# A change to a kernel

A Trainium2 kernel in Tile. Each change is traced through the code before it is run; then its result is given, and at the end why.

## The inputs

From the reference program:

~~~python
D_MODEL = 1024
BATCH = 1
SEQ = 2048
DEPTH = 1
CTX_LEN = 256
GRID_W = 64
HG_HEADS = 8
HG_HEAD_DIM = 128
HG_WIDTH = HG_HEADS * HG_HEAD_DIM
CONV_GROUPS = 8
CONV_WIDTH = 1024
CONV_K = 3
MIX_WIDTH = HG_WIDTH + CONV_WIDTH
HG_COLS = 5 * HG_WIDTH
CONV_COLS = 4 * CONV_WIDTH
IN_COLS = HG_COLS + CONV_COLS
CHUNK = 64
EPS = 1e-6
kernel_name = 'hymba_hgrn2_shortconv_prefix_dit'
_drawn_inputs = setup_inputs
def setup_inputs(seed: int = 0) -> dict:
    key = jax.random.key(seed)
    ks = jax.random.split(key, 13)
    f32 = jnp.float32
    x = jax.random.normal(ks[0], (BATCH, SEQ, D_MODEL), f32)
    c = jax.random.normal(ks[1], (BATCH, D_MODEL), f32)
    ctx = jax.random.normal(ks[2], (BATCH, CTX_LEN, D_MODEL), f32)
    c_ctx = jax.random.normal(ks[3], (D_MODEL,), f32)
    norm_w = 1.0 + 0.02 * jax.random.normal(ks[4], (DEPTH, D_MODEL), f32)
    w_ada = 0.5 * D_MODEL ** -0.5 * jax.random.normal(ks[5], (DEPTH, D_MODEL, 3 * D_MODEL), f32)
    b_ada = 0.02 * jax.random.normal(ks[6], (DEPTH, 3 * D_MODEL), f32)
    w_in = D_MODEL ** -0.5 * jax.random.normal(ks[7], (DEPTH, D_MODEL, IN_COLS), f32)
    hg_lb_logits = 0.1 * jax.random.normal(ks[8], (2, DEPTH + 1, HG_WIDTH), f32)
    hg_onorm_w = 1.0 + 0.02 * jax.random.normal(ks[9], (DEPTH, HG_HEAD_DIM), f32)
    conv_w = CONV_K ** -0.5 * jax.random.normal(ks[10], (DEPTH, CONV_K, CONV_WIDTH), f32)
    w_out = MIX_WIDTH ** -0.5 * jax.random.normal(ks[11], (DEPTH, MIX_WIDTH, D_MODEL), f32)
    final_norm_w = 1.0 + 0.02 * jax.random.normal(ks[12], (D_MODEL,), f32)
    return {'x': x, 'c': c, 'ctx': ctx, 'c_ctx': c_ctx, 'norm_w': norm_w, 'w_ada': w_ada,
            'b_ada': b_ada, 'w_in': w_in, 'hg_lb_logits': hg_lb_logits, 'hg_onorm_w': hg_onorm_w,
            'conv_w': conv_w, 'w_out': w_out, 'final_norm_w': final_norm_w}
def setup_inputs(seed=0):
    import zlib
    import numpy as np
    out = dict(_drawn_inputs(seed))
    spreads = {}
    factors = {'ctx': 64.0,
     'c_ctx': 64.0,
     'norm_w': 6.53,
     'b_ada': 2.905,
     'hg_lb_logits': 33.684,
     'hg_onorm_w': 64.0,
     'final_norm_w': 8.357}
    for name, (base, spread) in spreads.items():
        noise = np.random.default_rng([zlib.crc32(name.encode()), seed]).standard_normal(out[name].shape)
        drawn = base * np.exp(spread * noise) if base else spread * noise
        out[name] = __import__('jax').numpy.asarray(drawn.astype(out[name].dtype))
    for name, factor in factors.items():
        out[name] = (out[name] * factor).astype(out[name].dtype)
    return out
~~~

## The kernel

This version passes the check below. Parts that the changes do not touch are left out, as marked.

~~~python
from contextlib import ExitStack
import numpy as np
import concourse.bass as bass
import concourse.tile as tile
from concourse import mybir
from concourse._compat import with_exitstack
F32 = mybir.dt.float32
F16 = mybir.dt.float16
BF16 = mybir.dt.bfloat16
I32 = mybir.dt.int32
U8 = mybir.dt.uint8
AF = mybir.ActivationFunctionType
# ... lines 13 to 18 left out
SEQ = 2048
CTX = 256
NT = SEQ + CTX
GW = 512
NG = SEQ // GW
NCH = GW // P
HK = KT // 2
HW = GW // 2
# ... lines 27 to 38 left out
PACE = {"load": 0.0, "square": 0.22, "norm": 2.51, "turn": 9.58, "late": 4.0, "c_first": 1.5,
        "c_levels": 4.27, "c_keys": 0.85, "c_states": 0.31, "values": 0.65, "begin": 1.0, "levels": 1.55, "held": 1.1,
        "level5": 2.6, "level6": 1.14, "keys": 1.0, "states": 2.0, "out": 0.53, "states2": 1.14,
        "out2": 1.0, "scale": 0.73, "turn_y": 0.54, "rstd": 0.63, "pause": 2.78}
def paced(weight, fn):
    return PACE.get(weight, weight), fn
# ... lines 45 to 47 left out
def hybrid_layer(ctx: ExitStack, tc, x, cx, w_ada, b_ada, w_in, w_out, fnorm_w, small_d, masks, ident_d, sel_d, out):
    nc = tc.nc
    V, S, G, PE, SY = nc.vector, nc.scalar, nc.gpsimd, nc.tensor, nc.sync
    cp = ctx.enter_context(tc.tile_pool(name="cp", bufs=1))
    sp = ctx.enter_context(tc.tile_pool(name="sp", bufs=8))
    wp = ctx.enter_context(tc.tile_pool(name="wp", bufs=4))
    rp = ctx.enter_context(tc.tile_pool(name="rp", bufs=10))
    scg = tc.tile_pool(name="scp", bufs=2, side="right")
    scp = scg.__enter__()
# ... lines 57 to 61 left out
    pm = ctx.enter_context(tc.tile_pool(name="pm", bufs=1, space=PSUM))
# ... lines 63 to 66 left out
    Hr = [{r: dp.tile([P, HK, 2, len(r), HW], F16, name=f"Hd{g}{r[0]}", tag=f"Hd{g}{r[0]}") for r in ROWS}
          for g in range(NG)]
    Hd = [{o: Hr[g][r][:, :, :, i] for r in ROWS for i, o in enumerate(r)} for g in range(NG)]
    Xd = dp.tile([P, KT, GW], F32, name="Xd", tag="Xd")
    Gd = [dp.tile([P, SEQ], F32, name=f"Gd{hd}", tag=f"Gd{hd}") for hd in range(HEADS)]
    yT = [dp.tile([P, 2 * HEADS, GW], F32, name=f"yT{g}", tag=f"yT{g}") for g in range(NG)]
    turn_bank = [0]
    def bank(i, nm):
        return pm.tile([P, 512], F32, tag=f"m{i}", name=nm)
# ... lines 76 to 79 left out
    def ring(nm):
        return rp.tile([P, GW], F32, tag="ring", name=nm)
    def q_tile(nm):
        return qp.tile([P, 2, GW], F32, tag="Q", name=nm, bufs=6)
    def f_tile(nm):
        return scp.tile([P, 2, GW], F32, tag="f", name=nm)
    def k_tile(nm):
        return scp.tile([P, 2, GW], F32, tag="K", name=nm)
# ... lines 88 to 91 left out
    def stage_tile(nm):
        return wp.tile([P, D], F32, tag="stage", name=nm, bufs=4)
# ... lines 94 to 97 left out
    def rsqrt(ss, n, inv_n, nm):
# ... lines 99 to 104 left out
        for _ in range(3):
# ... lines 106 to 109 left out
    def pow2_scale(rs, nm, keep=False, room=0, rb=None):
        ps = px_t(f"ss_{nm}")
        if rb is None:
# ... lines 113 to 115 left out
        if keep:
            st = cp.tile([P, 4], F32, name=f"sc_{nm}")
        else:
            st = sp.tile([P, 4], F32, tag="scale", name=f"sc_{nm}", bufs=12)
        sti = st.bitcast(I32)
# ... lines 121 to 123 left out
        return st
    def split(st, src, hi, lo):
        S.activation(hi, src, AF.Copy, scale=st[:, 0:1])
        V.scalar_tensor_tensor(lo, src, st[:, 0:1], hi, ALU.mult, ALU.subtract)
    small = cp.tile([P, sum(SMALL.values())], F32, name="small")
    SY.dma_start(small, small_d)
    par, at = {}, 0
# ... lines 131 to 147 left out
    def wa_hop(nm):
        return hp.tile([P, D], F32, tag="hop", name=nm)
    def modulate(between, vq):
        pada = pa_t("pada")
        homes = [f_tile, k_tile, f_tile, k_tile, q_tile, q_tile] + [wa_hop] * 4
# ... lines 153 to 197 left out
    def norm_group(ntile, src, row0, m, nm, first_ops=None, space=q_tile, direct=None):
# ... lines 199 to 201 left out
        before = None if first_ops is not None else "x0" if m else f"x{row0 // GW - 1}"
# ... lines 203 to 212 left out
        def scaled():
            rstd = rsqrt(ssq[:, :ntile], ntile, 1.0 / D, nm)
            for i in range(ntile):
                if i % 2 and first_ops is None:
# ... lines 217 to 225 left out
        def raw(k, space=pa_t):
            pt = transposed(k, space)
            raws[k] = ring(f"h32_{nm}{k}")
            if k % 2 and space is pa_t:
# ... lines 230 to 244 left out
        def cast(eng, hi, src):
            if eng is G:
# ... lines 247 to 257 left out
        def store2(ops, k, row, eng):
            n2 = len(ops)
# ... lines 260 to 265 left out
            pair = hp.tile([P, 2, n2, HW], F16, tag="pair", name=f"hp{ops[0]}_{nm}{k}", bufs=4)
# ... lines 267 to 269 left out
            g = row0 // GW
            if n2 == 2:
# ... lines 272 to 274 left out
        def turn(k):
# ... lines 276 to 283 left out
            if first_ops is not None:
# ... lines 285 to 294 left out
        def combine(k, a, b, whole):
            b11, b12, b21, b22 = a[:, :HW], a[:, HW:], b[:, :HW], b[:, HW:]
            t = ring(f"ht_{nm}{k}")
            t1, t2 = t[:, :HW], t[:, HW:]
            V.tensor_tensor(t1, b12, b11, ALU.subtract)
            V.tensor_tensor(t2, b22, t1, ALU.subtract)
# ... lines 301 to 307 left out
            V.tensor_tensor(b21, b21, t2, ALU.subtract)
            store2(("T4",), k, b21, G)
        return ([paced("load", lambda i=i: load(i)) for i in range(ntile)],
                [paced("square", lambda i=i: square(i)) for i in range(ntile)] + [paced("norm", norm)],
                [paced("turn", lambda k=k: turn(k)) for k in range(HK)],
                [paced("late", lambda k=k: late_turn(k)) for k in range(HK)],
# ... lines 314 to 316 left out
    def finish_w(w, nm):
        w.sx = sp.tile([P, 2], F32, tag="sx", name=f"sx_{nm}", bufs=10)
        for m in range(2):
            V.tensor_tensor(w.sx[:, m:m + 1], w.st[:, 1:2], hsc[m][:, 1:2], ALU.mult)
# ... lines 321 to 323 left out
    def load_pair(col0, col1, nm, own=False, a21_at=None):
        w = W()
        stage, rs = [], []
        for i, c0 in enumerate((col0, col1)):
            sg_ = wp.tile([P, KT, P], F32, tag="stage", name=f"ws_{nm}{i}", bufs=4)
# ... lines 329 to 340 left out
        def begin():
            w.st = pow2_scale(None, nm, rb=rs[2])
# ... lines 343 to 354 left out
            if a21_at is not None:
                w.ops["A21"] = a21_at
                split(w.st, a21, *a21_at)
        def whole():
            split(w.st, stage[0], t["a"][0], t["a"][1])
            V.tensor_tensor(a21, a11, a21, ALU.subtract)
        def part(name, src):
            return lambda: split(w.st, src(), *w.ops[name])
# ... lines 363 to 367 left out
        w.rest = [lambda: behind(lambda: sizes(0)), lambda: behind(lambda: sizes(1))] + [lambda: None] * gap
        w.rest += [begin, whole, part("S1", lambda: t["s1"]), sum_a, part("A22", lambda: a22),
# ... lines 370 to 412 left out
    def tot7_tile(nm):
        return qp.tile([P, 2 * NCH], F32, tag="tot7", name=nm, bufs=12)
    class Seg:
        def __init__(s, hd, tok0, n, m, nm):
            s.hd, s.tok0, s.n, s.m, s.nm = hd, tok0, n, m, nm
            s.small = n < GW
            s.f = s.K = None
        def open_gates(s):
            if s.f is None:
# ... lines 422 to 458 left out
        def query_end(s):
            s.Q = q_tile(f"Q_{s.nm}")
# ... lines 461 to 471 left out
        def start_levels(s):
            s.tot = ring(f"tot_{s.nm}") if s.small else scp.tile([P, 2 * GW], F32, tag="tot", name=f"tot_{s.nm}",
# ... lines 474 to 483 left out
        def mixed(s, lev):
            B = 1 << lev
            n = s.n
            s.km = scp.tile([P, GW], F32, tag="km", name=f"km{lev}_{s.nm}", bufs=3)
            S.activation(sub(s.km, 0, [[2 * B, n // (2 * B)], [B, 2], [1, B]]), mix(s.K, n, B, n // (2 * B)), AF.Copy)
        def held(s, lev):
            B = 1 << lev
            n = s.n
            qm = scp.tile([P, GW], F32, tag="qm", name=f"qm{lev}_{s.nm}", bufs=1)
# ... lines 493 to 502 left out
        def levels(s, lev):
# ... lines 504 to 506 left out
            pt = pa_t(f"A{lev}_{s.nm}")
            for i in range(2):
                for ch in range(NCH):
# ... lines 510 to 515 left out
            at = [pt[:, i * P:(i + 1) * P].rearrange("p (c t) -> p c t", c=NCH) for i in range(2)]
            if lev == 0:
                s.Ac = scp.tile([P, NCH, SB], F32, tag="Ac", name=f"Ac_{s.nm}")
                S.activation(s.Ac, at[0], AF.Copy)
            for i in range(2) if lev else (1,):
                V.copy_predicated(s.Ac, sub(mask, (lev - 1 + i) * SB, [[0, NCH], [1, SB]]), at[i])
        def level5(s):
            n = s.n
            s.pt = pa_t(f"A5_{s.nm}")
            for ch in range(NCH):
# ... lines 526 to 532 left out
        def level6(s):
            n = s.n
            for ch in range(NCH):
# ... lines 536 to 543 left out
            A3 = s.A.rearrange("p (c t) -> p c t", c=NCH)
# ... lines 545 to 569 left out
    def context_steps(h):
        s = h.ctx
        def states():
            h.S = []
            for i in range(2):
                pt = s.outer(i)
                st = new_state(f"s0_{s.nm}{i}")
                c0, c1 = order(i, 2)
                S.activation(st, pt[:, c0 * P:(c0 + 1) * P], AF.Copy)
                V.scalar_tensor_tensor(st, st, s.decay(i, c1), pt[:, c1 * P:(c1 + 1) * P], ALU.mult, ALU.add)
                h.S.append(st)
# ... lines 581 to 584 left out
        return [paced("c_first", first), paced("c_levels", lambda: s.level_ctx(range(3, NLEV))), paced("c_keys", s.key_turn),
                paced("c_states", states)]
    def scan_steps(h, s):
        prim = h.prim
        def states():
# ... lines 590 to 592 left out
            for ch in order(prim, NCH):
                s.Ss.append(Sp)
                Sn = new_state(f"S_{s.nm}_{ch}")
# ... lines 596 to 599 left out
            s.Ts = scp.tile([P, GW], F32, tag="Tsec", name=f"Ts_{s.nm}", bufs=5)
            S.activation(s.Ts, psec, AF.Copy)
        def outp():
            po = px_t(f"o_{s.nm}")
            qo = (1 - prim) * GW
            for ch, Sp in zip(order(prim, NCH), s.Ss):
# ... lines 606 to 608 left out
            s.o = s.qf[:, qo:qo + GW]
            S.activation(s.o, po, AF.Copy)
        return ([paced("values", s.value_turn), paced("begin", s.begin_levels)]
                + [paced("levels", lambda: s.levels(0)), paced("held", lambda: s.held(1)),
                   paced("levels", lambda: s.levels(2)), paced("held", lambda: s.held(3)),
                   paced("levels", lambda: s.levels(4))]
                + [paced("level5", s.level5), paced("level6", s.level6), paced("keys", s.key_turn), paced("states", states),
                   paced("out", outp)])
    ymax = cp.tile([P, 3 * HEADS, NG], F32, name="ymax")
# ... lines 618 to 620 left out
    def second_steps(h, j):
        s = h.segs[-1 - j]
        sec = 1 - h.prim
        qs = (1 - sec) * GW
        def states():
# ... lines 626 to 629 left out
            for ch in order(sec, NCH):
                s.Zs.append(Sp)
                if not (j == NG - 1 and ch == order(sec, NCH)[-1]):
                    Sn = new_state(f"Z_{s.nm}_{ch}")
# ... lines 634 to 636 left out
        def outp():
            po = px_t(f"o2_{s.nm}")
            for ch, Sp in zip(order(sec, NCH), s.Zs):
                PE.matmul(po[:, ch * P:(ch + 1) * P], s.qf[:, qs + ch * P: qs + (ch + 1) * P], Sp, start=True, stop=True)
            V.tensor_tensor(s.o, s.o, po, ALU.add)
            for ch in range(NCH):
                S.activation(junk[:, :P], s.o[:, ch * P:(ch + 1) * P], AF.Square,
                             accum_out=h.ssq[:, j * NCH + ch:j * NCH + ch + 1])
        return [paced("states2", states), paced("out2", outp)]
    def head_rstd(h):
        h.rstd = rsqrt(h.ssq, 16, 1.0 / P, f"o{h.hd}")
    def out_gates(h1, h2, g, w):
        z = [ring(f"z{h_.hd}_{g}") for h_ in (h1, h2)]
        gs = slice(g * GW, (g + 1) * GW)
        def end(i, h_):
            r = ring(f"zs{h_.hd}_{g}")
# ... lines 653 to 662 left out
    def y_steps(h, j):
        s = h.segs[-1 - j]
        def scale():
            s.sg = qp.tile([P, GW], F32, tag="sg", name=f"sg_{s.nm}", bufs=2)
            SY.dma_start(s.sg, Gd[h.hd][:, s.tok0:s.tok0 + GW])
            for ch in range(NCH):
                sl = slice(ch * P, (ch + 1) * P)
                S.activation(s.o[:, sl], s.o[:, sl], AF.Copy, scale=h.rstd[:, j * NCH + ch:j * NCH + ch + 1])
        def turn():
            pt = px_t(f"oT_{s.nm}")
            for ch in range(NCH):
# ... lines 674 to 677 left out
            put_y(h.hd, s.tok0 // GW, y)
        return [paced("scale", scale), paced("turn_y", turn)]
    class Conv:
        def __init__(s, b, groups):
            s.b, s.groups, s.nm = b, groups, f"{b}_{groups[0]}"
            s.n = HW * len(groups)
            s.cv = [None, None]
        def new(s, nm):
            return ring(f"{nm}_{s.nm}")[:, :s.n]
# ... lines 687 to 743 left out
    def seven(left, right, nk, n, nm, tick, sx, tmp, done, c11, c12, c21, c22):
# ... lines 745 to 754 left out
        def keep(ps, nm_):
            r = tmp(f"{nm_}_{nm}")
# ... lines 757 to 795 left out
    def load_C(pool, tp, names):
        for o in names:
            C[tp][o] = pool.tile([P, HK, 2, GW], F16, name=f"C{tp}{o}")
# ... lines 799 to 810 left out
    def settle(w):
        while w.rest:
            w.rest.pop(0)()
# ... lines 814 to 816 left out
    def wo_scan(k):
        for j in range(2):
            half = hp.tile([P, GW], F32, tag="pair", name=f"wos{k}{j}", bufs=4)
            SY.dma_start(half, w_out[0, k * P:(k + 1) * P, j * GW:(j + 1) * GW])
            S.activation(junk[:, :GW], half, AF.Abs, accum_out=late.rs[:, 2 * k + j:2 * k + j + 1])
# ... lines 822 to 826 left out
    Wd = {o: dp.tile([P, 2, KT, GW], F16, name=f"Wd{o}", tag=f"Wd{o}") for o in OPS}
    def wo_steps(k):
        t = {}
        def store(op, src):
            pair = rp.tile([P, 2, GW], F16, tag="ring", name=f"wp{op}_{k}")
            split(late.sc, src, pair[:, 0], pair[:, 1])
            SY.dma_start(Wd[op][:, :, k, :], pair)
        def one():
            for i in range(2):
                r = ext.op.tile([P, D], F32, tag="row", name=f"wo{i}_{k}", bufs=2)
                SY.dma_start(r, w_out[0, (k + i * KT) * P:(k + i * KT + 1) * P, :])
                t[i + 1, 1], t[i + 1, 2] = r[:, :GW], r[:, GW:]
# ... lines 839 to 849 left out
        return [paced(1.0, f_) for f_ in (one, two, lambda: store("T1", t["t1"]), three, lambda: store("T3", t[2, 2]),
# ... lines 851 to 859 left out
    Gr = dp.tile([P, GW], F32, name="Gr", tag="Gr")
    def gate_sums():
        pg, wa = [], {}
        def load(k):
            wa[k] = flat(q_tile(f"wg{k}"))
# ... lines 865 to 881 left out
        return [paced(1.0, f_) for f_ in steps_ + [rows]]
    def gate_steps():
# ... lines 884 to 899 left out
        return [paced(0.0, rows), paced(3.0, lambda: None), paced(1.0, end)]
# ... lines 901 to 907 left out
    def out_prep(t):
# ... lines 909 to 912 left out
        def load():
# ... lines 914 to 916 left out
            for i in ("11", "12", "21", "22"):
                if i == "12":
                    A[i] = wp.tile([P, KT, P], F32, tag="e", name=f"y{i}_{nm}", bufs=2)
                else:
                    A[i] = wp.tile([P, KT, P], F32, tag="stage", name=f"y{i}_{nm}", bufs=4)
# ... lines 922 to 924 left out
        def put(name, src):
            pool, x_ = (wp, "w") if nput[0] % 6 > 1 else (ext.op, "o")
            nput[0] += 1
            ops[name] = [pool.tile([P, KT, P], F16, tag=f"{x_}{y}", name=f"{y}{name}_{nm}", bufs=4 if x_ == "w" else 2)
# ... lines 929 to 956 left out
    for hd in range(HEADS):
# ... lines 958 to 961 left out
        for i, g in enumerate(order(h.prim, NG)):
            s = Seg(hd, g * GW, GW, 0, f"{hd}_{g}")
# ... lines 964 to 974 left out
    stretch = [("head", hd, i) for hd in range(HEADS) for i in range(NG)]
    stretch += [("conv", 0, g) for g in range(NG)]
# ... lines 977 to 979 left out
    for wi, (kind, a, i) in enumerate(stretch):
        units, chain, extra = [], [], []
        if kind == "head":
            h = heads[a]
            sg_, c_ = h.segs[i], h.ctx
            g = sg_.tok0 // GW
            zk, vk = z_key(h), v_key(h)
            if wi == 0:
                units += [(zk, "plain", 1, lambda ps, w, s_=sg_: s_.gate_in(0, ps, w)),
                          (zk, "plain", 2, lambda ps, w, s_=sg_: s_.gate_in(1, ps, w)),
                          (vk, "plain", 1, sg_.value_in), (vk, "plain", 2, sg_.query_in),
                          (zk, "ctx", 1, lambda ps, w, c_=c_: c_.gate_in(0, ps, w)),
                          (zk, "ctx", 2, lambda ps, w, c_=c_: c_.gate_in(1, ps, w)), (vk, "ctx", 1, c_.value_in)]
            else:
                units.append((zk, "head", g, sg_.gates))
                if i == 0:
                    units += [(zk, "ctx", 1, lambda ps, w, c_=c_: c_.gate_in(0, ps, w)),
                              (zk, "ctx", 2, lambda ps, w, c_=c_: c_.gate_in(1, ps, w))]
                units.append((vk, "head", g, sg_.values))
                if i == 0:
                    units.append((vk, "ctx", 1, c_.value_in))
            if (i % 2 == 1) if a > 1 else (a == 0 and i > 0) or (a == 1 and i == 3):
                units.append(gate_unit(h, g))
            if i == 1:
                chain += context_steps(h)
        else:
            cvx = Conv(a, [i] if kind == "conv" else [2 * i, 2 * i + 1])
            c0 = cv0 + a * P
            g = i
            units.append((wkey(c0 + 2 * 1024, c0), kind, i, cvx.first))
            units.append((wkey(c0 + 1024, c0 + 3 * 1024), kind, i, cvx.second))
        group_of.append(g if kind != "pair" else None)
        if wi > 0 and stretch[wi - 1][0] == "head":
            _, pa_h, pi = stretch[wi - 1]
            chain += scan_steps(heads[pa_h], heads[pa_h].segs[pi])
        prev = None
        if kind == "head" and a:
            prev = heads[a - 1]
        elif kind == "conv":
            prev = tail
        if prev is not None:
            if i == 1:
                for j in range(NG):
                    extra += second_steps(prev, j)
                extra.append(paced("rstd", lambda prev=prev: head_rstd(prev)))
            elif i == 2:
                extra += y_steps(prev, 0)
                if prev is tail:
                    extra += y_steps(prev, 1)
            elif i == 3:
                extra += y_steps(prev, 1) if prev is not tail else y_steps(prev, 3)
                extra += y_steps(prev, 2)
        older = None
        if i == 0 and a >= 2 and kind == "head":
            older = heads[a - 2]
        if i == 0 and kind == "conv":
            older = heads[-2]
        if older is not None:
            extra += y_steps(older, 3)
        if kind == "head" and a >= 6:
            n = (a - 6) * NG + i
            extra += [paced(0.2, lambda k=k: wo_scan(k)) for k in (2 * n, 2 * n + 1)]
        if kind == "pair":
            n = (a - 1) * 2 + i
            if n == 0:
                extra.append(paced(1.0, wo_scale))
            elif n < 9:
                rest = [paced(8.0, lambda: None)]
                extra += wo_steps(n - 1) + rest if i else rest + wo_steps(n - 1)
            elif n == 10:
                extra += gate_steps()
            elif n == 13:
                extra += [paced(w_, put_next) for w_ in (0.35, 0.35, 0.15, 0.15)]
        windows.append((units, chain, extra))
    uses = [u[0] for units, _, _ in windows for u in units]
    last = {wk: i for i, wk in enumerate(uses)}
    todo = [[], []]
    for wk in dict.fromkeys(uses):
        todo[wk[2]].append(wk)
    ws = {}
    ahead, loaded = [], []
    def load(own):
        wk = todo[own].pop(0)
        ws[wk] = load_pair(wk[0], wk[1], f"p{wk[0] // P}", own, extra_a21.pop(0) if extra_a21 and not own else None)
# ... lines 1064 to 1070 stand in the diff
            flush()
            w = ahead.pop() if ahead and not own else load(own)
            if wait:
                w.rest.append(load_ahead)
                deferred.append([wait, w])
                load_ahead()
            else:
                settle(w)
    hop = {}
    queue = []
    freed = [0]
    taken = [0]
    ready = [0]
    for wi, g in enumerate(group_of):
        if g is not None and wi > 1 and g != group_of[wi - 1]:
            queue += [(wi, g, o) for o in OPS]
    def prefetch():
        while queue and taken[0] < freed[0] + HOPS and queue[0][1] <= ready[0]:
            wi_, g_, o = queue.pop(0)
            t = hop_tile(f"hop{wi_}{o}")
            SY.dma_start(t, Hd[g_][o])
            hop.setdefault(wi_, {})[o] = t
            taken[0] += 1
    own1 = {}
    x1_norm = norm_group(NCH, x, GW, 0, "x1", None, stage_tile, own1)
    plain = [hp.tile([P, 2, 2, GW], F16, tag="hop", name=f"hop0_{i}") for i in range(KT // 2)]
    a21_ = hop_tile("a21")
    extra_a21 = [[a21_[:, :, hl, i * P:(i + 1) * P] for hl in range(2)] for i in range(2)]
    taken[0] = HOPS
    first = norm_group(NCH, x, 0, 0, "x0", plain)
    for _, st in first[0]:
        st()
    cond()
    SY.dma_start(ident, ident_d)
    for _, st in first[1]:
        st()
    small_params()
    next_w(0)
    pada = modulate(lambda k: first[4][k]() if k < KT - 2 else None, lambda: next_w(0))
    ctx_norm = norm_group(2, cx, 0, 1, "c")
    for _, st in ctx_norm[0] + x1_norm[0]:
        st()
    turned = modulate_end(pada)
    for k in (KT - 2, KT - 1):
        follow(turned, first[4][k])
    affine(0, 7)
# ... lines 1117 to 1123 stand in the diff
    hop[1] = own1
    def store_own():
        for o in OPS:
            SY.dma_start(Hd[1][o], own1[o])
    def store_first():
        for o in ("B11", "B21", "B22"):
            r, half = int(o[1]) - 1, int(o[2]) - 1
            for i in range(HK // 2):
                SY.dma_start(Hd[0][o][:, 2 * i:2 * i + 2],
                             plain[r * HK // 2 + i][:, :, :, half * HW:(half + 1) * HW])
    def set_ready(g):
# ... lines 1135 to 1140 stand in the diff
        for o, steps in enumerate((a, b)):
            sum_ = sum(w_ for w_, _ in steps)
            at = 0.0
            for n_, (w_, fn_) in enumerate(steps):
                out_.append((at / sum_ if sum_ else 0.0, o, n_, fn_))
                at += w_
        return [(at, fn_) for at, _, _, fn_ in sorted(out_, key=lambda e: e[:3])]
    def cost(u):
        return {"head": 7 * HK, "conv": 7 * HK, "ctx": KT, "plain": 2 * KT, "pair": 14 * HK}[u[1]]
    ui = 0
    def run(wi, units, steps):
        nonlocal ui
        total = sum(cost(u) for u in units) - (0 if units[-1][1] in ("ctx", "plain") else cost(units[-1]) // 7)
        pace = [0, 0]
        def tick(weight):
            pace[0] += weight
            for d_ in deferred:
                d_[0] -= 1
            while deferred and not deferred[0][1].rest:
                deferred.pop(0)
            if deferred and deferred[0][0] <= 0:
                deferred[0][1].rest.pop(0)()
            while not pending and pace[1] < len(steps) and steps[pace[1]][0] * total <= pace[0]:
                steps[pace[1]][1]()
                pace[1] += 1
        gw = wi
        while gw and group_of[gw] is not None and group_of[gw] == group_of[gw - 1]:
            gw -= 1
        turnover = wi + 1 < len(group_of) and group_of[wi + 1] != group_of[wi]
        for un, (wk, kind, i, fn) in enumerate(units):
            w = ws[wk]
            settle(w)
            if not hasattr(w, "sx"):
                finish_w(w, f"w{ui}")
            final = turnover and kind != "ctx" and all(u[1] == "ctx" for u in units[un + 1:])
            def retire(wk=wk, at=ui):
                if last[wk] == at:
                    next_w(wk[2], 4)
            if kind == "ctx":
                finish_unit()
                ps = bank(turn_bank[0], f"u{ui}")[:, :CTX]
                turn_bank[0] = 1 - turn_bank[0]
                for k in range(KT):
                    op, kk = w.ops[(("A11", "A12"), ("S1", "A22"))[i - 1][k // HK]], k % HK
                    r = k // HK * i
                    PE.matmul(ps, op[0][:, kk], hc[:, r, 0, kk], start=k == 0, stop=False)
                    PE.matmul(ps, op[0][:, kk], hc[:, r, 1, kk], start=False, stop=False)
                    PE.matmul(ps, op[1][:, kk], hc[:, r, 0, kk], start=False, stop=k == KT - 1)
                    tick(1)
                fn(ps, w)
                retire()
            elif kind == "plain":
                ps = bank(turn_bank[0], f"u{ui}")
                turn_bank[0] = 1 - turn_bank[0]
                for half in range(2):
                    hs = slice(half * HW, (half + 1) * HW)
                    for k in range(KT):
                        op, kk = w.ops[f"A{i}{k // HK + 1}"], k % HK
                        r = [plain[k // 2][:, k % 2, hl, hs] for hl in range(2)]
                        PE.matmul(ps[:, hs], op[0][:, kk], r[0], start=k == 0, stop=False)
                        PE.matmul(ps[:, hs], op[0][:, kk], r[1], start=False, stop=False)
                        PE.matmul(ps[:, hs], op[1][:, kk], r[0], start=False, stop=k == KT - 1)
                        tick(1)
                fn(ps, w)
                retire()
            elif kind == "pair":
                def pair_step(o, last_unit=ui == len(uses) - 1):
                    tick(2)
                    if o and last_unit and o != OPS[6]:
                        load_wo(7 + OPS.index(o), 8 + OPS.index(o))
                seven(w.ops.get, lambda o, hl, k, i=i: C[i][o][:, k, hl, :], HK, GW, f"{ui}", pair_step,
                      w.sx[:, 0:1], ring, retire, *fn(w))
            else:
                def step(o, final=final):
                    tick(1)
                    if o and final and (wi > 1 or OPS.index(o) < 4):
                        freed[0] += 1
                        prefetch()
                seven(w.ops.get, lambda o, hl, k: hop[gw][o][:, k, hl, :], HK, HW, f"{ui}", step,
                      w.sx[:, 0:1], u_tile, retire, *fn(w))
            ui += 1
        while pace[1] < len(steps):
            steps[pace[1]][1]()
            pace[1] += 1
        if wi == 0:
            freed[0] += 5
        if group_of[wi] is not None:
            prefetch()
    for wi, (units, chain, extra) in enumerate(windows):
        if wi < NG - 1:
            n1 = x_norm[wi + 1]
            n2 = x_norm[wi + 2] if wi + 2 < NG else None
            ready_ = [paced(0.0, lambda g=wi + 1: set_ready(g))]
            early = (ctx_norm[1] + ctx_norm[2] + n1[1] if wi == 0 else []) + n1[2] + ready_
            if wi == 0:
                more_params()
                early.insert(0, paced(0.1, store_first))
                early += [paced(0.1, lambda: next_w(1, 6))]
            if wi == 1:
                store_own()
# ... lines 1241 to 1249 stand in the diff
        if wi == NG - 1:
            extra = extra + gate_sums()
        if wi >= NG:
            ready[0] = NG
        run(wi, units, merge_steps(chain, extra))
        if stretch[wi] == ("conv", 0, 1):
            close_scan()
        elif stretch[wi] == ("conv", 0, 3):
            afterwards.append(close_heads)
        elif stretch[wi] == ("pair", 7, 0):
            load_wo(0, 6)
            afterwards.append(lambda: load_wo(6, 7))
        elif stretch[wi] == ("pair", 7, 1):
            afterwards.append(lambda: load_wo(13, 14))
    def out_pair(t, tick):
        g = t // 2
        nm = f"o{t}"
        ops = opsd[t]
        xt, ssq = [], []
        for m in range(2):
            r0 = (2 * t + m) * P
            xt.append([ext.op.tile([P, GW], F32, tag="xt", name=f"x{m}{j}_{nm}", bufs=4) for j in range(2)])
            for j in range(2):
                SY.dma_start(xt[m][j], x[0, r0:r0 + P, j * 512:(j + 1) * 512])
            ssq.append(sp.tile([P, 16], F32, tag="ssq", name=f"fssq{m}_{nm}", bufs=4))
        def add(m, j, r):
            V.tensor_tensor(xt[m][j], xt[m][j], r, ALU.add)
            S.activation(junk[:, :512], xt[m][j], AF.Square, accum_out=ssq[m][:, j:j + 1])
        def block(m, j):
            def evac(put):
                r = ring(f"r{m}{j}_{nm}")
                put(r)
                V.tensor_tensor(r, r, late.gate[:, j * 512:(j + 1) * 512], ALU.mult)
                add(m, j, r)
                if t == NP_ - 1 and (m, j) == (1, 1):
                    G.tensor_tensor(xt[m][j], xt[m][j], late.fw[:, 512:], ALU.mult)
            return evac
        def end(m):
            V.tensor_tensor(ssq[m][:, 2:3], ssq[m][:, 0:1], ssq[m][:, 1:2], ALU.add)
            rstd = rsqrt(ssq[m][:, 2:3], 1, 1.0 / D, f"f{m}_{nm}")
            for j in range(2):
                js = slice(j * 512, (j + 1) * 512)
                if t < NP_ - 1 or (m, j) == (1, 0):
                    V.scalar_tensor_tensor(xt[m][j], xt[m][j], rstd, late.fw[:, js], ALU.mult, ALU.mult)
                else:
                    S.activation(xt[m][j], xt[m][j], AF.Copy, scale=rstd)
                    if m == 0:
                        G.tensor_tensor(xt[m][j], xt[m][j], late.fw[:, js], ALU.mult)
                r0 = (2 * t + m) * P
                (SY if j or (t == NP_ - 1 and m == 0) else S).dma_start(out[0, r0:r0 + P, js], xt[m][j])
        def c12(put):
            block(0, 1)(put)
            end(0)
        def c21(x_):
            r = ring(f"r10_{nm}")
            V.scalar_tensor_tensor(r, x_, osc[g], late.gate[:, :512], ALU.mult, ALU.mult)
            add(1, 0, r)
            end(1)
        seven(ops.get, wo_at, KT, GW, nm, tick, osc[g], ring, lambda: None, block(0, 0), c12, c21, block(1, 1))
    products = [0]
    def out_tick(o):
        if o:
            products[0] += 1
            for _ in range(2):
                if 1 < products[0] and nput[0] < products[0] + 6:
                    put_next()
    for t in range(NP_):
        out_pair(t, out_tick)
    finish_unit()
    for g_ in reversed(pools):
        g_.__exit__(None, None, None)
_INS = ['x', 'c', 'ctx', 'c_ctx', 'norm_w', 'w_ada', 'b_ada', 'w_in', 'hg_lb_logits', 'hg_onorm_w',
        'conv_w', 'w_out', 'final_norm_w']
def _arrays(inputs):
    i_ = {n: np.asarray(inputs[n]) for n in _INS}
    cols = {"cc": np.concatenate([i_["c"].reshape(KT, P), i_["c_ctx"].reshape(KT, P)]),
            "bada": i_["b_ada"][0, :2 * D].reshape(2 * KT, P), "nw": i_["norm_w"].reshape(KT, P),
            "lg": i_["hg_lb_logits"].reshape(4 * HEADS, P), "onw": i_["hg_onorm_w"].reshape(1, P),
            "cw": i_["conv_w"].reshape(3 * 8, P)}
    a = {"in_x": i_["x"], "in_ctx": i_["ctx"], "in_w_ada": i_["w_ada"], "in_b_ada": i_["b_ada"],
# ... lines 1330 to 1356 left out
~~~

## The check

Each version is built for the chip and then run in the instruction-level simulator with its race detector on. The run must end, and the outputs must be finite and agree with the reference within bounds. A version can fail by a data race, a semaphore race, a deadlock, NaN or inf, wrong values, a read of memory that it has not written, or a refusal by the build. The simulator fills memory that was never written with NaN and refuses most reads of bytes that still belong to an earlier tile. Tile gives a tile its slot at its first write; tiles of one tag take their slots in the order in which the code first writes them, while other ready work may be reordered; a deadlock over slots is found when the kernel is built.

## Change 1, to the kernel above

~~~diff
--- before.py
+++ after.py
@@ -1064,7 +1064,7 @@
         loaded.append(ws[wk])
         return ws[wk]
     def load_ahead():
-        if todo[0] and not ahead and not loaded[-2].rest:
+        if todo[0] and not ahead and not loaded[-2].rest and ready[0] >= NG - 1:
             ahead.append(load(0))
     def next_w(own, wait=0):
         if todo[own] or (ahead and not own):
@@ -1117,7 +1117,7 @@
     for _, st in first[2]:
         st()
     follow(lows["x0"][:3], lambda: affine(1, 7))
-    x_norm = [None, x1_norm] + [norm_group(NCH, x, g * GW, 0, f"x{g}", None, wa_hop if g == 2 else q_tile)
+    x_norm = [None, x1_norm] + [norm_group(NCH, x, g * GW, 0, f"x{g}", None, wa_hop if g == 2 else stage_tile)
                                 for g in range(2, NG)]
     for n_, o in enumerate(OPS):
         own1[o] = hop_tile(f"hop1{o}") if n_ < 4 else qp.tile([P, HK, 2, HW], F16, tag="Q", name=f"hop1{o}", bufs=6)
@@ -1135,6 +1135,8 @@
         ready[0] = max(ready[0], g)
         if g == 2:
             freed[0] += NCH
+        if g == NG - 1:
+            load_ahead()
         prefetch()
     def merge_steps(a, b):
         out_ = []
@@ -1241,9 +1243,10 @@
                 for _, st in n1[0]:
                     st()
                 taken[0] += NCH
-                early = n1[1] + [paced(14.0, lambda: None)] + early
-            if n2 is not None and wi:
-                early += [paced("pause", lambda: None)] + n2[0] + n2[1]
+                x3 = [st for _, st in n2[0]]
+                t2 = n1[2]
+                early = (n1[1] + [paced(14.0, lambda: None)] + t2[:2] + [paced(0.0, x3[0]), paced(0.0, x3[1])] + t2[2:3]
+                         + [paced(0.0, x3[2]), paced(0.0, x3[3])] + t2[3:] + ready_ + n2[1])
             extra = early + extra
         elif wi in (NG, NG + 1):
             extra = first[3][(wi - NG) * 2:(wi - NG) * 2 + 2] + extra
~~~

### Trace

1. Hunks in order.
- `load_ahead` gains `and ready[0] >= NG - 1`. It touches the order of first writes in tag "stage" of `wp` (bufs=4) and the lists `ahead` and `loaded`.
- `x_norm[3]` takes its four row tiles from `stage_tile` (`[P, D]` F32, tag "stage") in place of `q_tile` (tag "Q", bufs=6).
- `set_ready(3)` calls `load_ahead()` before `prefetch()`.
- Window 1's step list is rebuilt: x3's loads go between x2's turns at weight 0.0, then `ready_`, then x3's square and norm steps. The "pause" step is gone.

2. Python validity. `NG = 2048 // 512 = 4`, so the gate opens at `ready[0] >= 3`. `ready = [0]` is bound before any call of `load_ahead`. The first call with a nonzero wait is `next_w(1, 6)` in window 0; the earlier `next_w(0)` calls take `settle(w)`. `x3` holds bare functions, since `[st for _, st in n2[0]]` drops the weight, and `paced(0.0, x3[0])` wraps each again. `PACE.get(0.0, 0.0)` returns 0.0. `n1[1]`, `t2`, `ready_` and `n2[1]` are lists of pairs. Types agree.

3. Is any step lost or doubled in window 1? The lines above are under the branch where x2 is loaded and `taken[0] += NCH` runs. That this is `wi == 1` follows from x2 being loaded there and from the old `n1[1] + [paced(14.0, ...)] + early`. Before, `early` was `n1[2] + ready_`, then pause, `n2[0]`, `n2[1]`. The new list is `n1[1]`, 14.0, `t2[:2]`, x3 loads 0 and 1, `t2[2:3]`, x3 loads 2 and 3, `t2[3:]`, `ready_`, `n2[1]`. `t2` has HK = 4 entries, sliced 2+1+1. x3 has NCH = 4 loads. Nothing is missing. For wi = 2, `wi + 2 = 4` is not below NG, so `n2` is None and the removed condition would have added nothing. For wi = 0 the old condition `n2 is not None and wi` was false too.

4. Does x3's square come after its load, and its turn after its norm? Loads 0 to 3 precede `n2[1]` in window 1, and `n1[2]` of window 2 (x3's turns) follows. `merge_steps` sorts by position, list and index `n_`, so zero weights keep the list order. Every read sees a written tile.

5. Who holds the "stage" slots? The sequence of first writes is:
- the first pair (2) and the second pair (2), both settled because `next_w(0)` has wait 0;
- x1's rows (4), loaded before window 0;
- the gate pair (2) from `next_w(1, 6)`;
- formerly the ahead pair A (2), because `loaded[-2]` was the settled second pair;
- now x3's rows (4), then A at `set_ready(3)`.

Four slots: the gate pair takes two of x1's, x3 loads 0 and 1 take the other two, and x3 loads 2 and 3 need the gate pair's. A then needs x3's.

6. Is x1 free when x3 loads 0 and 1 come? x1's turns are `n1[2]` of window 0, where `ready_` and `next_w(1, 6)` come after them. All x1 turns are therefore traced before window 1.

7. Is the gate pair's staging released before x3 loads 2 and 3, or does a cycle form? Window 1 has three head-type units: gates, values and the gate unit (`a == 0 and i > 0`). Total cost is 28·3 − 4 = 80 ticks. Early weights are 4·0.22 + 2.51 = 3.39, then 14, then 4·9.58 = 38.32, then 3.39, in all 59.1. x3 load 0 stands at (3.39 + 14 + 19.16)/59.1 = 0.618, tick 50. Load 2 stands at 46.13/59.1 = 0.78, tick 63.

The gate pair's `rest` list is popped once per tick after 6 ticks. Its full length, `gap` included, is not printed. It does not matter: the gate unit starts after 52 ticks with `settle(w)`, which empties `w.rest`. Every reader of the gate staging tiles is thus traced before tick 63. The release depends only on earlier work, so no slot cycle closes.

8. Could another "stage" writer slip between x3's rows and x3's turns? Candidates are `load_pair` through `load_ahead` or through `retire`. `load_ahead` is shut until `ready[0]` is 3, and `set_ready(wi + 1)` gives 3 only in window 2, after `n1[2]` in that list. The gate pair's appended `load_ahead` runs in window 1 and returns without loading. `retire` calls `next_w` only when `last[wk] == at`. Head 0's two keys are used through window 3. The gate unit recurs for a = 0, i = 1..3, and at a = 1, i = 3; its key function is not printed, but `out_gates(h1, h2, ...)` serves two heads, which fits one key to the last of these. No stage demand appears in window 2 before x3's turns.

9. Pair A at `set_ready(3)`. In window 2 the early list is four turns and `ready_`, so `ready_` stands at position 1.0 of 80 ticks: it fires at tick 80, or in the trailing loop at the latest. `ahead` is empty, `todo[0]` holds head 1's keys, and `loaded` is [first, second, gate], so `loaded[-2].rest` is empty and A loads. Its staging slots come from x3's tiles, whose turns are already traced.

10. Window 3 takes A from `ahead`. When the first key retires, `next_w(0, 4)` pops A, then its `load_ahead()` sees `loaded[-2]` = gate pair, with empty rest, and loads B. `loaded` is [first, second, gate, A] then, exactly the state the old version had. From window 3 on, the stage sequence is the same. `extra_a21` was consumed by the first two pairs, so A takes none in either version.

11. What if `load_ahead` had stayed shut at a point that needs a pair? `next_w` falls back to `load(own)` when `ahead` is empty, and `ws[wk]` for windows 0 to 2 covers only the first, second and gate pairs. No lookup fails.

12. Is the tile shape accepted by the norm group? The load lines are left out. x1 is already built with `stage_tile`, `first_ops` None, and x2 with `wa_hop`, both `[P, D]` F32. x3 follows the same parameters except `direct`, which x2 also leaves at its default. x3's late steps are not run: only `first[3]` is used, at windows NG and NG+1. So no read of x3's stage tile comes later than its turns.

13. Tag "Q": four first writes disappear from a 6-slot tag also used by `own1`, the query tiles and the context rows. Each `Q` tile is still written and read as before, and fewer claims cannot add a slot wait. No pool grows: "stage" stays 4 × 4 KiB per partition.

14. DMA order: x3's loads read the input `x` in DRAM and write recycled SBUF. The Trainium skill's DMA page says placing two DMAs on one queue does not order them, so the slot reuse needs completion waits. These accesses are all to tracked pool tiles with no hand-written semaphore, and the release of each tile depends on all its accessors. A's DMA over x3's tiles gets the same treatment. PSUM banks used by the turns are unchanged, and the store and prefetch of `Hd` stay tied to `ready_` following the four turns.

15. Weighing. The arithmetic of x3 is the same and only its home and time move. The riskiest new access is the first write of x3 rows 2 and 3 into the slots of the gate pair's staging. `settle(w)` at the start of the gate unit, tick 52 against tick 63, closes it. The next is A's load over x3's rows, closed by the gate on `ready[0]` and by `ready_` standing after `n1[2]`. What remains is risk in unprinted lines. The forecast is that the version passes.

Verdict before the run: it passes the check (chance of passing: 88 in 100).

### Result

The version passed the check. It also gave the right result on a Trainium2 chip.

## Why change 1 passed

A near version deadlocked:

~~~text
DeadlockException: Deadlock detected!
Tile xt_x32_1669 (needed by I-1670, InstDMACopy from kernel.py::207) is waiting for a slot of tag 'stage' of pool 'wp' (bufs=4); all of that tag's slots are held by ws_p250_1037, ws_p251_1039, xt_x30_1556, xt_x31_1558.
Tile km3_0_1_2128 (needed by I-2129, InstActivation from kernel.py::488) is waiting for a slot of tag 'km' of pool 'scp' (bufs=3); all of that tag's slots are held by km0_0_1_1951, km1_0_1_2001, km2_0_1_2039.
Tile tot_0_2_2614 (needed by I-2671, InstTensorTensor from kernel.py::409) is waiting for a slot of tag 'tot' of pool 'scp' (bufs=1); all of that tag's slots are held by tot_0_1_1949.
[cut]
~~~

From that version to this one:

~~~diff
--- before.py
+++ after.py
@@ -1065,5 +1065,5 @@
         return ws[wk]
     def load_ahead():
-        if todo[0] and not ahead and not loaded[-2].rest:
+        if todo[0] and not ahead and not loaded[-2].rest and ready[0] >= NG - 1:
             ahead.append(load(0))
     def next_w(own, wait=0):
@@ -1136,4 +1136,6 @@
         if g == 2:
             freed[0] += NCH
+        if g == NG - 1:
+            load_ahead()
         prefetch()
     def merge_steps(a, b):
~~~

The place most likely to break is tag "stage" of `wp`, four slots, once x3's rows live there. Unclaimed `ahead` pairs do not drain: their `rest` runs only after `next_w` pops them, and head 0's keys first retire in window 3.

The near version's `load_ahead` lacked `and ready[0] >= NG - 1`. `next_w(1, 6)` in window 0 calls `load_ahead()` at once. There `loaded[-2]` is the settled second pair, so a pair was staged before x3. The message shows two slots held by `ws_p250_1037` and `ws_p251_1039`, two by `xt_x30_1556` and `xt_x31_1558`, and `xt_x32_1669` waiting. Pair p25 is likely that ahead pair: the gate pair drains by `settle(w)`, and these lines would not help if it were the holder. x3's rows 0 and 1 cannot go until x3's norm and turns, which need rows 2 and 3. The waits on `km` and `tot` likely follow from the first.

Here the gate stays shut until `set_ready(3)`, which window 2 runs after `n1[2]`, x3's turns. The call added there then stages the pair in slots whose release depends only on earlier work.

The deciding rule is from the code and the stated slot order: no tile whose release lies after x3's turns may take a "stage" slot before x3's four rows.

The trace in hindsight. Step 8 decided it, with step 5's order of claims and step 9's point for pair A: the gate keeps A out until x3's turns are traced. The recount agrees: 28·3 − 4 = 80 ticks, weights 59.1, x3 load 0 at tick 50, load 2 at tick 63. Step 15 ranks the gate pair's slots first, while the near run points to the ahead pair, which steps 8 and 9 do close. Step 7 rests on left-out `rest` contents and on `gate_unit`, step 8 on the unprinted gate key, and step 12 on the unprinted load lines. The pass settles that no slot cycle formed through these. The chip run gave the right result as well.

To carry over. When tiles move into a tag that a prefetch also uses, list that tag's first writes in order and check that no prefetched tile, whose release has to wait for the moved tiles' reads, takes a slot that they need before the moved tiles have all been written.
